# A change to a kernel

A Trainium2 kernel in Tile for eight cores. Each change is traced through the code before it is run; then its result is given, and at the end why.

## The inputs

From the reference program:

~~~python
D_MODEL = 1024
BATCH = 1
SEQ = 1024
DEPTH = 2
GRID_W = 64
CTX_LEN = 256
EPS = 1e-6
Q_BLOCK = 128
ROPE_THETA = 10000.0
F32 = jnp.float32
POOL_WINDOWS = (2, 4, 8, 16)
POOL_GROUP = D_MODEL // 8
POOL_WIDTH = POOL_GROUP * len(POOL_WINDOWS)
DIFF_HEADS = 4
DIFF_HEAD_DIM = 64
DIFF_V_DIM = 2 * DIFF_HEAD_DIM
DIFF_QK_WIDTH = DIFF_HEADS * 2 * DIFF_HEAD_DIM
DIFF_WIDTH = DIFF_HEADS * DIFF_V_DIM
AB_IN_WIDTH = POOL_WIDTH + 2 * DIFF_QK_WIDTH + DIFF_WIDTH
AB_OUT_WIDTH = POOL_WIDTH + DIFF_WIDTH
MLA_HEADS = 16
MLA_NOPE = 64
MLA_ROPE = 32
MLA_QK = MLA_NOPE + MLA_ROPE
MLA_V = 64
MLA_Q_RANK = 384
MLA_KV_RANK = 256
FFN_HIDDEN = -(-(8 * D_MODEL) // (3 * 256)) * 256
N_AB = (DEPTH + 1) // 2
N_MLA = DEPTH // 2
kernel_name = "hybrid_pool_diffattn_mla_prefix_dit"
~~~

The reference program's inputs, by name, type and shape, before any split over the cores:

~~~text
x: bfloat16 [1, 1024, 1024]
c: bfloat16 [1, 1024]
ctx: bfloat16 [1, 256, 1024]
c_ctx: bfloat16 [1024]
mod_w: bfloat16 [2, 1024, 6144]
mod_b: bfloat16 [2, 6144]
norm_mix_g: bfloat16 [2, 1024]
norm_ffn_g: bfloat16 [2, 1024]
ffn_w_gate: bfloat16 [2, 1024, 2816]
ffn_w_up: bfloat16 [2, 1024, 2816]
ffn_w_down: bfloat16 [2, 2816, 1024]
ab_w_in: bfloat16 [1, 1024, 2048]
ab_w_out: bfloat16 [1, 1024, 1024]
pool_w: bfloat16 [1, 4, 128, 128]
pool_scale: bfloat16 [1, 512]
diff_q_norm_g: bfloat16 [1, 64]
diff_k_norm_g: bfloat16 [1, 64]
diff_lam_q1: bfloat16 [1, 64]
diff_lam_k1: bfloat16 [1, 64]
diff_lam_q2: bfloat16 [1, 64]
diff_lam_k2: bfloat16 [1, 64]
diff_subln_g: bfloat16 [1, 128]
mla_w_dq: bfloat16 [1, 1024, 384]
mla_q_lat_g: bfloat16 [1, 384]
mla_w_uq: bfloat16 [1, 384, 1536]
mla_w_dkv: bfloat16 [1, 1024, 288]
mla_kv_lat_g: bfloat16 [1, 256]
mla_w_ukv: bfloat16 [1, 256, 2048]
mla_q_norm_g: bfloat16 [1, 96]
mla_k_norm_g: bfloat16 [1, 96]
mla_w_out: bfloat16 [1, 1024, 1024]
~~~

## The kernel

This version passes the check below. Parts that the changes do not touch are left out, as marked.

~~~python
import numpy as np
import concourse.bass as bass
from concourse import mybir
F32 = mybir.dt.float32
BF = mybir.dt.bfloat16
F16 = mybir.dt.float16
FR = mybir.dt.float32r
AF = mybir.ActivationFunctionType
OP = mybir.AluOpType
AX = mybir.AxisListType
ET = mybir.EngineType
DEBUG = False
DBGN = []
P = 128
EPS = 1e-6
GROUPS = [list(range(8))]
KB = 1024
def input_shard_spec():
    return {}
def _rope_tables(n_freq):
    f = (10000.0 ** (-np.arange(n_freq, dtype=np.float32) / np.float32(n_freq))).astype(np.float32)
    t = np.arange(1024)
    ang = np.concatenate([(t // 64).astype(np.float32)[:, None] * f, (t % 64).astype(np.float32)[:, None] * f], -1)
    n = 2 * n_freq
    out = np.zeros((P, 2, 10, n), np.float32)
    out[:, 0, :2] = 1.0
    out[:, 0, 2:] = np.cos(ang).reshape(8, P, n).transpose(1, 0, 2)
    out[:, 1, 2:] = np.sin(ang).reshape(8, P, n).transpose(1, 0, 2)
    return out
# ... lines 30 to 33 left out
        def full(n):
            m = np.zeros((n, n), np.float32)
            for t in range(n):
                lo, hi = max(t - w // 2, 0), min(t - w // 2 + w, n)
                m[lo:hi, t] = 1.0 / (hi - lo)
                m[t, t] -= 1.0
            return m
# ... lines 41 to 47 left out
_SZ = {F32: 4, FR: 4, BF: 2, F16: 2}
class Arena:
    def __init__(self, pool, lo, hi):
        self.pool, self.lo, self.hi, self.cur = pool, lo, hi, lo
    def t(self, shape, dt, name, bufs=1):
        n = _SZ[dt]
        for s in shape[1:]:
            n *= s
        n = (n + 31) // 32 * 32
        assert self.cur + n * bufs <= self.hi, (name, self.cur, n * bufs, self.hi)
        off = self.cur
        self.cur += n * bufs
        if bufs == 1:
            return self.pool.tile(shape, dt, name=name, tag=name, offset=off, bufs=1)
        return [self.pool.tile(shape, dt, name=f"{name}_{i}", tag=f"{name}_{i}", offset=off + i * n, bufs=1) for i in range(bufs)]
def kernel(tc, ins, outs):
    nc = tc.nc
    V, A, G, T, SY = nc.vector, nc.scalar, nc.gpsimd, nc.tensor, nc.sync
    out = outs[0]
    def dbg(name, ap):
        if DEBUG:
            d = nc.dram_tensor("dbg_" + name, list(ap.shape), ap.dtype if ap.dtype != FR else F32, kind="Internal")
            G.dma_start(out=d[tuple(slice(None) for _ in ap.shape)], in_=ap if ap.dtype != FR else ap.bitcast(F32))
            DBGN.append("dbg_" + name)
    def bc(ap, axis, n):
        u = ap.unsqueeze(axis)
        s = list(u.shape)
        s[axis] = n
        return u.to_broadcast(s)
    def allgather(pairs):
        with tc.collective(replica_groups=GROUPS, shared_outs=[d for d, _ in pairs], sems=1) as cc:
            (rv,) = cc.sems
            for d, s in pairs:
                cc.remote_dma_broadcast_einops(d, s, remote_sem=rv, repeat="R p f -> S p R f")
            cc.wait_inc(rv, 16 * len(pairs), acquire=[d for d, _ in pairs])
    def alltoall(dst, src):
        with tc.collective(replica_groups=GROUPS, shared_outs=[dst], sems=1) as cc:
            (rv,) = cc.sems
            cc.remote_dma_broadcast_einops(dst, src, remote_sem=rv, rearrange="R p S f -> S p R f")
            cc.wait_inc(rv, 16, acquire=[dst])
    def rsqrt(dst, src, scale, tmp):
        A.activation(tmp, src, AF.Ln, bias=epsc[0:src.shape[0], :], scale=scale)
        A.activation(dst, tmp, AF.Exp, scale=-0.5)
    def dep(a, b, sync=True):
        tc.add_manual_dep(a.ins, b.ins.name, mybir.DependencyInfo(
            mybir.DependencyClass.Sync if sync else mybir.DependencyClass.NoSync, mybir.DependencyReason.DATA), reason="order")
# ... lines 94 to 99 left out
    with ExitStack() as es:
        pp = es.enter_context(tc.sbuf_pool(name="pp", bufs=1))
        big = es.enter_context(tc.sbuf_pool(name="big", bufs=1))
        psp = es.enter_context(tc.psum_pool(name="psp", bufs=1))
        def bank(i, shape, dt, name):
            return psp.tile(shape, dt, name=name, tag=f"b{i}", bufs=1)
        NRING, NG = 8, 11
        RING0, WD0, LW0, C0, TOP = 0, 64 * KB, 108 * KB, 137 * KB, 196 * KB
        A.preload_act_table_set("natural_log_exp_and_others")
        ident32 = pp.tile([P, P], F32, name="ident32")
        identb = pp.tile([P, P], BF, name="identb")
        ident16 = pp.tile([P, P], F16, name="ident16")
        onesr = pp.tile([P, P], FR, name="onesr")
        epsc = pp.tile([P, 1], F32, name="epsc")
        rowsA = pp.tile([48, P], BF, name="rowsA")
        rowsB = pp.tile([96, P], BF, name="rowsB")
        SY.dma_start(out=rowsA[0:8, :], in_=ins["c"][0].rearrange("(k p) -> k p", p=P))
        A.dma_start(out=ident32[:], in_=eye_d[:, :])
        A.dma_start(out=rowsA[8:16, :], in_=ins["c_ctx"].rearrange("(k p) -> k p", p=P))
# ... lines 119 to 122 left out
        vecA = pp.tile([P, 48], F32, name="vecA")
        vecB = pp.tile([P, 96], F32, name="vecB")
        mv = pp.tile([P, 8, 4], F16, name="mv")
        modl = [pp.tile([P, 48, 2], F32, name=f"mod{l}") for l in range(2)]
        G1 = [pp.tile([P, 8, 2], F32, name=f"G1_{l}") for l in range(2)]
        G2 = [pp.tile([P, 8, 2], F32, name=f"G2_{l}") for l in range(2)]
        neglam = pp.tile([P, 1], F32, name="neglam")
        sublng = pp.tile([P, 1], F32, name="sublng")
        hT = pp.tile([P, 8, 160], F32, name="hT")
        sh1 = pp.tile([P, 8, 2], F16, name="sh1")
        shF = [pp.tile([P, 8, 2], F16, name=f"shF{l}") for l in range(2)]
        brow = pp.tile([2, 672], F16, name="brow")
        msk = pp.tile([2, 160], F32, name="msk")
        lg = pp.tile([5, P], BF, name="lg")
        def wslice(w, lo, n):
            return w[:, bass.ds(lo, n)].rearrange("(k p) f -> p k f", p=P)
# ... lines 139 to 161 left out
        def load_x(i):
            src = ins["ctx"][0] if i == 0 else ins["x"][0, (i - 1) * 256:i * 256]
            return SY.dma_start(out=xt[i][:], in_=src.rearrange("(t p) f -> p t f", p=P))
# ... lines 165 to 210 left out
        PQ = l0.t([P, 10, 320], F32, "PQ")
        qkn = l0.t([P, 10, 2, 65], F32, "qkn")
        UD = l0.t([P, 10, 2, 64], F16, "UD")
        VA = l0.t([P, 10, 129], F16, "VA")
        QT = l0.t([P, 1280], FR, "QT")
        KT = l0.t([P, 1280], FR, "KT")
# ... lines 217 to 225 left out
        def mod_mms(pm, wm, parts):
            for hf in range(2):
                for q in range(8 * parts):
                    k, hl = q // parts, q % parts
                    T.matmul(pm[:, hf * 2:hf * 2 + 2], wm[:, k, hf * 128:(hf + 1) * 128], mv[:, k, hl * 2:hl * 2 + 2],
                             start=(q == 0), stop=(q == 8 * parts - 1))
        def x_tile(t, eng):
            xti = xt[t // 2][:, t % 2, :]
            pt = bank(2 + t % 2, [P, 8, 128], BF, f"ptx{t}")
            for k in range(8):
                T.transpose(out=pt[:, k, :], in_=xti[:, k * 128:(k + 1) * 128], identity=identb[:])
            if eng is A:
                A.activation(xT[:, :, t * 128:(t + 1) * 128], pt[:], AF.Copy)
            else:
                V.tensor_copy(xT[:, :, t * 128:(t + 1) * 128], pt[:])
        def rope_tab(i, hf):
            sl = slice(hf * 32, hf * 32 + 32)
            so = slice(32 - hf * 32, 64 - hf * 32)
            G.tensor_tensor(tC[:, :, i, sl], rope0[:, 0], bc(growf[:, i, sl], 1, 10), OP.mult)
            G.tensor_tensor(tS[:, :, i, sl], rope0[:, 1], bc((ngrow if hf == 0 else growf)[:, i, so], 1, 10), OP.mult)
        def proj_tile(t):
            v = 1 if t < 2 else 0
            pj = bank(4 + t % 2, [P, 512], F32, f"pj{t}")
            for k in range(8):
                T.matmul(pj[:, 0:320], xT[:, k, t * 128:(t + 1) * 128], wp[v][:, k, :], start=(k == 0), stop=(k == 7))
            rs = rsx[:, t:t + 1] if t < 2 else mr0[:, t - 2, 4:5]
            V.scalar_tensor_tensor(PQ[:, t], pj[:, 0:320], rs, shW[:, v], op0=OP.mult, op1=OP.add)
# ... lines 253 to 266 left out
        def tr_pair(g, n):
            pt = bank(6 + n % 2, [P, 2, 2, 128], F32, f"ptq{g}")
            for b in range(2):
                for i in range(2):
                    T.transpose(out=pt[0:65, b, i, :], in_=qkn[:, 2 * g + i, b, :], identity=ident32[:])
            A.activation(KT[0:65, g * 256:(g + 1) * 256], pt[0:65, 1].rearrange("p a b -> p (a b)"), AF.Copy)
            A.activation(QT[0:65, g * 256:(g + 1) * 256], pt[0:65, 0].rearrange("p a b -> p (a b)"), AF.Copy)
# ... lines 274 to 395 left out
        PT_ = wdA.t([P, 10, 256], F16, "PT", bufs=2)
# ... lines 397 to 400 left out
        def gated(d):
            if gate[0] is not None:
                dep(d, gate[0])
            return d
# ... lines 405 to 407 left out
        def load_gu(l, c):
            o = RING0 + (c % NRING) * 8 * KB
            g_ = big.tile([P, 8, 256], BF, name=f"wg{l}_{c}", tag=f"wg{l}_{c}", offset=o, bufs=1)
            u_ = big.tile([P, 8, 256], BF, name=f"wu{l}_{c}", tag=f"wu{l}_{c}", offset=o + 4 * KB, bufs=1)
            gated(SY.dma_start(out=g_[:], in_=ins["ffn_w_gate"][l, :, c * 256:(c + 1) * 256].rearrange("(k p) f -> p k f", p=P)))
            gated(SY.dma_start(out=u_[:], in_=ins["ffn_w_up"][l, :, c * 256:(c + 1) * 256].rearrange("(k p) f -> p k f", p=P)))
            wg_t[l, c], wu_t[l, c] = g_, u_
# ... lines 415 to 447 left out
        for b in range(5):
            dst = modl[0][:, 16 + 16 * b:32 + 16 * b, :] if b < 2 else modl[1][:, 16 * (b - 2):16 * (b - 1), :]
            G.tensor_copy(dst.rearrange("p (r h) v -> p r (h v)", h=2), mrx[:, :, 4 * b:4 * b + 4])
        G.tensor_tensor(modl[0][:, 16:48, :], modl[0][:, 16:48, :], bc(vecB[:, 16:48], 2, 2), OP.add)
        G.tensor_tensor(modl[1][:], modl[1][:], bc(vecB[:, 48:96], 2, 2), OP.add)
        V.scalar_tensor_tensor(G2[0][:], modl[0][:, 32:40, :], 1.0, bc(vecA[:, 32:40], 2, 2), op0=OP.add, op1=OP.mult)
        V.scalar_tensor_tensor(G1[1][:], modl[1][:, 8:16, :], 1.0, bc(vecA[:, 24:32], 2, 2), op0=OP.add, op1=OP.mult)
        V.scalar_tensor_tensor(G2[1][:], modl[1][:, 32:40, :], 1.0, bc(vecA[:, 40:48], 2, 2), op0=OP.add, op1=OP.mult)
        V.tensor_copy(sh1[:], modl[1][:, 0:8, :])
        for l in range(2):
# ... lines 458 to 463 left out
        def nk(u):
            return 2 if u == 0 else 10
        def max_pieces(n):
            u = units[n]
            out_ = []
            for qi in range(2):
# ... lines 470 to 472 left out
                for c in range(nch):
                    def f(qi=qi, t=t, c=c, nch=nch):
                        w = min(512, w_all - c * 512)
                        sn = bank(sncnt[0] % 3, [P, 512], F32, f"sn{sncnt[0]}")
                        sncnt[0] += 1
                        T.matmul(sn[:, 0:w], QT[:, t * 128:(t + 1) * 128], KT[:, c * 512:c * 512 + w], start=True, stop=True)
                        mxt = mx_[(2 * n + qi) % 3]
                        V.reduce_max(mxt[:, c:c + 1], sn[:, 0:w], axis=AX.X)
                        if c == nch - 1:
                            V.reduce_max(mn_[n % 3][:, qi, 64:65], mxt[:, 0:nch], axis=AX.X, negate=True)
                    out_.append(f)
            return out_
        def max_tr(n):
            u = units[n]
            pm = bank(6, [P, 2, 128], F32, f"pmn{n}")
            for qi in range(2):
                T.transpose(out=pm[0:65, qi, :], in_=mn_[n % 3][:, qi, :], identity=ident32[:])
            A.activation(QT[64:65, u * 256:(u + 1) * 256], pm[64:65].rearrange("p a b -> p (a b)"), AF.Copy)
        def st_group(n, g):
            u = units[n]
            st = bank(3 + stcnt[0] % 2, [P, 2, 256], F32, f"st{stcnt[0]}")
            stcnt[0] += 1
            for j in range(2):
                i = 2 * g + j
                T.matmul(st[:, j, :], KT[:, i * 128:(i + 1) * 128], QT[:, u * 256:(u + 1) * 256], start=True, stop=True)
            A.activation(PT_[n % 2][:, 2 * g:2 * g + 2, :], st[:], AF.Exp)
        def pv_pieces(n):
            u = units[n]
            po = bank(5, [P, 2, 256], F32, f"po{n}")
            out_ = []
            for qi in range(2):
                for i in range(nk(u)):
                    def f(qi=qi, i=i):
                        T.matmul(po[:, qi, 0:129], PT_[n % 2][:, i, qi * 128:(qi + 1) * 128], VA[:, i, :], start=(i == 0), stop=(i == nk(u) - 1))
                    out_.append(f)
            def fin():
                V.reciprocal(rc_[n % 2][:].unsqueeze(2), po[:, :, 128:129])
                V.tensor_tensor(on_[n % 2][:], po[:, :, 0:128], bc(rc_[n % 2][:], 2, 128), OP.mult)
            def tr():
                pt = bank(7, [P, 2, 128], F16, f"pto{n}")
                for qi in range(2):
                    T.transpose(out=pt[:, qi, :], in_=on_[n % 2][:, qi, :], identity=ident16[:])
                if u == 0:
                    A.activation(osend[:, :, 128:160], pt[:].rearrange("p t (s f) -> p (t s) f", s=4), AF.Copy)
                else:
                    A.activation(osend[:, 2 * u - 2:2 * u, 0:128], pt[:], AF.Copy)
            return out_, fin, tr
        pw_ = {}
        def wo_mm(ms, ks):
            for m in ms:
                if m // 3 not in pw_:
                    pw_[m // 3] = bank((6, 5, 7)[m // 3], [P, 3, 160], F32, f"pwo{m // 3}")
            for k in ks:
                for m in ms:
                    T.matmul(pw_[m // 3][:, m % 3, :], wo[:, k, m * 128:(m + 1) * 128], mix[:, k, :], start=(k == 0 and m % 3 == 0),
                             stop=(k == 7), skip_group_check=True)
        def own_tokens():
            ptx = bank(0, [P, 8, 128], BF, "ptxo")
            for k in range(8):
                T.transpose(out=ptx[:, k, :], in_=xo[:, k * 128:(k + 1) * 128], identity=identb[:])
            V.tensor_copy(xTo[:, :, 0:128], ptx[:])
            ptc = bank(1, [P, 8, 128], BF, "ptco")
            for k in range(8):
                T.transpose(out=ptc[:, k, 0:32], in_=co[:, k * 128:(k + 1) * 128], identity=identb[0:32, 0:32])
            V.tensor_copy(xTo[:, :, 128:160], ptc[:, :, 0:32])
        fb = {}
        def ffn_bias(l, br, bk):
            nv = 2 if l == 0 else 1
            pb = bank(bk, [2, 2, 256], F32, f"pfb{l}")
            for i, w_ in enumerate((wg_t[l, 0], wu_t[l, 0])):
                for k in range(8):
                    T.matmul(pb[0:nv, i, :], shF[l][:, k, 0:nv], w_[:, k, :], start=(k == 0), stop=(k == 7))
            A.activation(br[:], pb[0:nv].rearrange("v a b -> v (a b)"), AF.Copy)
            fb[l] = br
        def l1_bias0():
            pb = bank(2, [2, 512], F32, "pb0")
            for k in range(8):
                T.matmul(pb[:, 0:288], sh1[:, k, :], wdkv[:, k, :], start=(k == 0), stop=(k == 7))
            V.tensor_copy(brow[:, 0:288], pb[:, 0:288])
        def l1_bias1():
            pb2 = bank(7, [2, 512], F32, "pb1")
            for k in range(8):
                T.matmul(pb2[:, 0:384], sh1[:, k, :], wdq[:, k, :], start=(k == 0), stop=(k == 7))
            V.tensor_copy(brow[:, 288:672], pb2[:, 0:384])
        def warm(n, bk, nm):
            pj = bank(bk, [P, 4, 128], F32, "warm" + nm)
            for _ in range(n):
                T.matmul(pj[:], ident16[:], bc(ident16[:], 1, 4), start=True, stop=True)
        def ffn_tiles(l, NT, ar):
            t = {}
            t["fT"] = ar.t([P, 8, NT], F16, f"fT{l}")
            t["hid"] = ar.t([P, 22, NT], F16, f"hid{l}")
            t["br"] = ar.t([2 if l == 0 else 1, 512], F16, f"br{l}")
            return t
        wd_t = {}
        stt = {}
        def load_wd(l, b):
            w_ = big.tile([P, 22, 256], BF, name=f"wd{l}_{b}", tag=f"wd{l}_{b}", offset=WD0 + b * 11 * KB, bufs=1)
            for q in range(2):
                gated(SY.dma_start(out=w_[:, q * 11:(q + 1) * 11], in_=ins["ffn_w_down"][l, q * 1408:(q + 1) * 1408, b * 256:(b + 1) * 256].rearrange("(k p) f -> p k f", p=P)))
            wd_t[l, b] = w_
        def ffn(l, NT, ar, tt, residual, filler, started, after_gu, pre_block, after_block):
            nv = 2 if NT > 128 else 1
            Gv, mod = G2[l], modl[l]
            fT, hid = tt["fT"], tt["hid"]
            hsq = ar.t([P, 8, NT], FR, f"hsqf{l}")
            hg = ar.t([P, 8, NT], F32, f"hgf{l}")
            hGf = ar.t([P, 8, NT], F16, f"hGf{l}")
            rs = ar.t([P, NT], F32, f"rsf{l}")
# ... lines 582 to 589 left out
            def gu_banks(c):
                pgu[c] = (bank(1 + c % 2, [P, 2, NT], F32, f"pg{l}_{c}"), bank(3 + c % 2, [P, 2, NT], F32, f"pu{l}_{c}"))
            ORD = [0, 3, 6, 1, 4, 7, 2, 5]
            def gu_k(c, k, src, fin):
                for w_, p_ in zip((wg_t[l, c], wu_t[l, c]), pgu[c]):
                    for i in range(2):
                        T.matmul(p_[:, i, :], w_[:, k, i * 128:(i + 1) * 128], src[:, k, :], start=(k == ORD[0] and i == 0), stop=(fin and k == ORD[7]),
                                 skip_group_check=True)
            def first(k):
                if k == ORD[0]:
                    gu_banks(0)
                T.matmul(pss[:, 0:NT], onesr[:], hsq[:, k], start=(k == ORD[0]), stop=(k == ORD[7]))
                gu_k(0, k, hGf, False)
            LAG = 3
            for n, m in enumerate(ORD):
                residual(m)
                A.activation(hsq[:, m], hT[:, m, 0:NT], AF.Square)
                if n % 2:
                    A.activation(hGf[:, m, 0:128], hT[:, m, 0:128], AF.Copy, scale=Gv[:, m, 0:1])
                else:
                    V.tensor_scalar(hGf[:, m, 0:128], hT[:, m, 0:128], Gv[:, m, 0:1], None, op0=OP.mult)
                if NT > 128:
                    G.tensor_scalar(hGf[:, m, 128:NT], hT[:, m, 128:NT], Gv[:, m, 1:2], None, op0=OP.mult)
                if n >= LAG:
                    first(ORD[n - LAG])
            for k in ORD[8 - LAG:]:
                first(k)
            filler()
            A.activation(ln[:], pss[:, 0:NT], AF.Ln, bias=epsc[:], scale=1.0 / 1024)
            if nv == 2:
                A.activation(stf[:], ln[0:2, :], AF.Exp, scale=0.5)
                V.tensor_tensor(st2[:], stf[:], msk[:], OP.mult)
            else:
                A.activation(st2[:], ln[0:1, :], AF.Exp, scale=0.5)
            A.activation(rs[:], ln[:], AF.Exp, scale=-0.5)
            for gi in range(2):
                for i in range(2):
                    o = gi * 256 + i * 128
                    T.matmul(pgu[0][gi][:, i, :], fb[l][:, o:o + 128], st2[:], start=False, stop=True, skip_group_check=True)
            for n, k in enumerate(ORD):
                V.tensor_tensor(hg[:, k], hT[:, k, 0:NT], rs[:], OP.mult)
                if n % 2:
                    A.activation(fT[:, k, 0:128], hg[:, k, 0:128], AF.Identity, scale=Gv[:, k, 0:1], bias=mod[:, 24 + k, 0:1])
                else:
                    V.tensor_scalar(fT[:, k, 0:128], hg[:, k, 0:128], Gv[:, k, 0:1], mod[:, 24 + k, 0:1], op0=OP.mult, op1=OP.add)
                if NT > 128:
                    G.tensor_scalar(fT[:, k, 128:NT], hg[:, k, 128:NT], Gv[:, k, 1:2], mod[:, 24 + k, 1:2], op0=OP.mult, op1=OP.add)
            for i in range(2):
                V.tensor_tensor(tgu[i][:], pgu[0][i][:], bc(rs[:], 1, 2), OP.mult)
            for c in range(NG):
                if c == 0:
                    g_in, u_in = tgu
                    started()
                else:
                    gu_banks(c)
                    g_in, u_in = pgu[c]
                    if c == 1:
                        for k in ORD:
                            gu_k(c, k, fT, True)
                    else:
                        for w_, p_ in ((wg_t[l, c], g_in), (wu_t[l, c], u_in)):
                            for i in range(2):
                                for k in range(8):
                                    T.matmul(p_[:, i, :], w_[:, k, i * 128:(i + 1) * 128], fT[:, k, :], start=(k == 0), stop=(k == 7))
                if c < 3:
                    load_gu(l, NRING + c)
                elif c < 7 and l == 0:
                    load_wd(l, c - 3)
                sg, gu = sg_[c % 2], gu_[c % 2]
                A.activation(sg[:], g_in[:], AF.Exp, scale=-1.0)
                A.activation(sg[:], sg[:], AF.Ln, bias=1.0)
                A.activation(sg[:], sg[:], AF.Exp, scale=-1.0)
                V.tensor_tensor(gu[:], g_in[:], sg[:], OP.mult)
                V.tensor_tensor(hid[:, 2 * c:2 * c + 2], gu[:], u_in[:], OP.mult)
            after_gu()
            wd = [wd_t[l, b] for b in range(4)]
            for b in range(4):
                pds = [bank(5 + i, [P, NT], F32, f"pd{l}_{b}_{i}") for i in range(2)]
                for i in range(2):
                    m = 2 * b + i
                    for j in range(22):
                        T.matmul(pds[i][:], wd[b][:, j, i * 128:(i + 1) * 128], hid[:, j, :], start=(j == 0), stop=(j == 21))
                    stt[m] = V.scalar_tensor_tensor(hT[:, m, 0:128], pds[i][:, 0:128], modl[l][:, 40 + m, 0:1], hT[:, m, 0:128], op0=OP.mult, op1=OP.add)
                    if NT > 128:
                        V.scalar_tensor_tensor(hT[:, m, 128:NT], pds[i][:, 128:NT], modl[l][:, 40 + m, 1:2], hT[:, m, 128:NT], op0=OP.mult, op1=OP.add)
# ... lines 675 to 679 left out
        def l1_loads():
# ... lines 681 to 690 left out
            wo1 = st1["wo1"] = big.tile([P, 8, 1024], BF, name="wo1", tag="wo1", offset=LW0, bufs=1)
# ... lines 692 to 722 left out
        def l1_lat():
            lgT, wukf, wuqf = st1["lgT"], st1["wukf"], st1["wuqf"]
            plg = bank(7, [P, 512], BF, "plg")
            T.transpose(out=plg[:, 0:5], in_=lg[:, :], identity=identb[0:5, 0:5])
            V.tensor_copy(lgT[:], plg[:, 0:5])
            for i in range(2):
                G.tensor_scalar(st1["wukf"][:, i], wukv[:, i], lgT[:, i:i + 1], None, op0=OP.mult)
            for i in range(3):
                G.tensor_scalar(st1["wuqf"][:, i], wuq[:, i], lgT[:, 2 + i:3 + i], None, op0=OP.mult)
        def l1_down_banks():
            st1["pss"] = bank(0, [P, 512], F32, "pss1")
            st1["pc"] = bank(1, [P, 2, 160], F32, "pc")
            st1["pkr"] = bank(2, [P, 512], F32, "pkr")
            st1["pq"] = bank(3, [P, 3, 128], F32, "pq")
        def l1_scale(ar, m):
            hG, hsq = st1["hG"], st1["hsq1"][m]
            V.tensor_scalar(hG[:, m, 0:128], hT[:, m, 0:128], G1[1][:, m, 0:1], None, op0=OP.mult)
            V.tensor_scalar(hG[:, m, 128:160], hT[:, m, 128:160], G1[1][:, m, 1:2], None, op0=OP.mult)
            A.activation(hsq[:], hT[:, m], AF.Square)
        def l1_down(ar, m):
            hG, hsq = st1["hG"], st1["hsq1"][m]
            if m == 0:
                l1_down_banks()
            T.matmul(st1["pss"][:, 0:160], onesr[:], hsq[:], start=(m == 0), stop=(m == 7))
            for i in range(2):
                T.matmul(st1["pc"][:, i, :], wdkv[:, m, i * 128:(i + 1) * 128], hG[:, m, :], start=(m == 0 and i == 0), stop=False, skip_group_check=True)
            T.matmul(st1["pkr"][0:32, 0:160], wdkv[:, m, 256:288], hG[:, m, :], start=(m == 0), stop=False, skip_group_check=True)
            for i in range(3):
                T.matmul(st1["pq"][:, i, :], wdq[:, m, i * 128:(i + 1) * 128], hG[:, m, 0:128], start=(m == 0 and i == 0), stop=False, skip_group_check=True)
        def after_attn0():
# ... lines 753 to 760 left out
            for g in range(2):
# ... lines 762 to 764 left out
                pss = bank(3 + g, [P, 512], F32, f"psso{g}")
                T.matmul(pss[:, 0:320], onesr[:], osq[:, s].rearrange("p a b -> p (a b)"), start=True, stop=True)
                rsqrt(ors[:, s].rearrange("p a b -> p (a b)"), pss[:, 0:320], 1.0 / 128, oln[:, s].rearrange("p a b -> p (a b)"))
                V.scalar_tensor_tensor(mix[:, 4 + 2 * g:6 + 2 * g, :], oc[:, s], sublng[:, 0:1], ors[:, s], op0=OP.mult, op1=OP.mult)
            ffn_bias(0, f0t["br"], 1)
            def res(m):
                wo_mm([m], range(4, 8))
                p_ = pw_[m // 3][:, m % 3, :]
                V.scalar_tensor_tensor(hT[:, m, 0:128], p_[:, 0:128], modl[0][:, 16 + m, 0:1], xTo[:, m, 0:128], op0=OP.mult, op1=OP.add)
                V.scalar_tensor_tensor(hT[:, m, 128:160], p_[:, 128:160], modl[0][:, 16 + m, 1:2], xTo[:, m, 128:160], op0=OP.mult, op1=OP.add)
            ffn(0, 160, ar0, f0t, res, lambda: (l1_bias0(), l1_bias1()), l1_loads, l1_lat, l1_scale, l1_down)
        NU = len(units)
        with tc.manual_schedule(engines={ET.PE, ET.Pool}):
# ... lines 778 to 781 left out
            max_tr(0)
            prev = ptr = None
            for n in range(NU):
                mp = max_pieces(n + 2) if n + 2 < NU else []
                pv, fin, tr = prev if prev else ([], None, None)
                ng = nk(units[n]) // 2
                for g in range(ng):
                    st_group(n, g)
                    last = g == ng - 1
                    if g == 0 and n + 1 < NU:
                        max_tr(n + 1)
                    if g == 0 and ptr:
                        ptr()
                    for _ in range(len(pv) if last else min(5, len(pv))):
                        pv.pop(0)()
                    if fin and not pv:
                        fin()
                        fin = None
                    for _ in range(len(mp) if last else min(1 if g == 0 else 2, len(mp))):
                        mp.pop(0)()
                ptr = tr
                prev = pv_pieces(n)
# ... lines 804 to 823 left out
        cown = ca.t([P, 2, 160], F16, "cown")
        qown = ca.t([P, 3, 128], F16, "qown")
        csq = ca.t([P, 2, 160], FR, "csq")
        qsq = ca.t([P, 3, 128], FR, "qsq")
        crs = ca.t([P, 160], F32, "crs")
        cln = ca.t([P, 160], F32, "cln")
        qrs = ca.t([P, 128], F32, "qrs")
        qln = ca.t([P, 128], F32, "qln")
        pss, pc, pkr, pq = st1["pss"], st1["pc"], st1["pkr"], st1["pq"]
        with tc.manual_schedule(engines={ET.PE}):
            A.activation(lnh[:], pss[:, 0:160], AF.Ln, bias=epsc[:], scale=1.0 / 1024)
            A.activation(std_[:], lnh[0:2, :], AF.Exp, scale=0.5)
            V.tensor_tensor(std2[:], std_[:], msk[:], OP.mult)
            A.activation(evar[:], lnh[:], AF.Exp)
            A.activation(rsk0[:], lnh[0:32, :], AF.Exp, scale=-0.5)
            V.tensor_scalar(evar[:], evar[:], EPS, None, op0=OP.mult)
            for i in range(2):
                T.matmul(pc[:, i, :], brow[:, i * 128:(i + 1) * 128], std2[:], start=False, stop=True, skip_group_check=True)
            T.matmul(pkr[0:32, 0:160], brow[:, 256:288], std2[:], start=False, stop=True, skip_group_check=True)
            for i in range(3):
                T.matmul(pq[:, i, :], brow[:, 288 + i * 128:416 + i * 128], std2[:, 0:128], start=False, stop=True, skip_group_check=True)
            A.activation(csq[:], pc[:], AF.Square)
            pcs = bank(4, [P, 512], F32, "pcs")
            for i in range(2):
                T.matmul(pcs[:, 0:160], onesr[:], csq[:, i], start=(i == 0), stop=(i == 1))
            V.tensor_tensor(krown[:], pkr[0:32, 0:160], rsk0[:], OP.mult)
            V.scalar_tensor_tensor(cln[:], pcs[:, 0:160], 1.0 / 256, evar[:], op0=OP.mult, op1=OP.add)
            A.activation(cln[:], cln[:], AF.Ln)
            A.activation(crs[:], cln[:], AF.Exp, scale=-0.5)
            V.tensor_tensor(cown[:], pc[:], bc(crs[:], 1, 2), OP.mult)
            call = cb.t([P, 8, 320], F16, "call")
            krall = cb.t([32, 8, 160], F16, "krall")
            qall = cb.t([P, 8, 384], F16, "qall")
            KN = cb.t([P, 10, 2, 97], F16, "KN")
            QN = cb.t([P, 8, 2, 97], F16, "QN")
            VA1 = kv.t([P, 10, 2, 65], F16, "VA1")
            KT1 = kv.t([P, 2, 1280], F16, "KT1")
            QT1 = kv.t([P, 2, 1024], F16, "QT1")
            mn1 = cq.t([P, 2, 97], F16, "mn1", bufs=3)
            G.memset(KN[:, :, :, 96:97], 1.0)
            G.memset(QN[:, :, :, 96:97], 0.0)
            G.memset(VA1[:, :, :, 64:65], 1.0)
            for m_ in mn1:
                G.memset(m_[:, :, 0:96], 0.0)
            G.memset(KT1[96:128], 0.0)
            G.memset(QT1[96:128], 0.0)
            A.activation(qsq[:], pq[:], AF.Square)
            pqs = bank(5, [P, 512], F32, "pqs")
            for i in range(3):
                T.matmul(pqs[:, 0:128], onesr[:], qsq[:, i], start=(i == 0), stop=(i == 2))
            V.scalar_tensor_tensor(qln[:], pqs[:, 0:128], 1.0 / 384, evar[:, 0:128], op0=OP.mult, op1=OP.add)
            A.activation(qln[:], qln[:], AF.Ln)
            A.activation(qrs[:], qln[:], AF.Exp, scale=-0.5)
            V.tensor_tensor(qown[:], pq[:], bc(qrs[:], 1, 3), OP.mult)
            with tc.collective(replica_groups=GROUPS, shared_outs=[call[:], krall[:], qall[:]], sems=2) as cc:
                r0, r1 = cc.sems
                cc.remote_dma_broadcast_einops(call[:], cown[:].rearrange("p a b -> p (a b)"), remote_sem=r0, repeat="R p f -> S p R f")
                cc.remote_dma_broadcast_einops(krall[:], krown[:], remote_sem=r0, repeat="R p f -> S p R f")
                cc.remote_dma_broadcast_einops(qall[:], qown[:].rearrange("p a b -> p (a b)"), remote_sem=r1, repeat="R p f -> S p R f")
                cc.wait_inc(r0, 32, acquire=[call[:], krall[:]])
                cc.wait_inc(r1, 16, acquire=[qall[:]])
        dbg("call", call[:])
        dbg("qall", qall[:])
        wukf, wuqf, gcol, tCq, tSq, tCk, tSk = (st1[n] for n in ("wukf", "wuqf", "gcol", "tCq", "tSq", "tCk", "tSk"))
        cv = call[:].rearrange("p r (i f) -> p r i f", i=2)
        cctx = ca.t([P, 2, 8, 32], F16, "cctx")
        krctx = ca.t([32, 8, 32], F16, "krctx")
        def ctile(t, c):
            if t < 2:
                return cctx[:, c].rearrange("p r f -> p (r f)")[:, t * 128:(t + 1) * 128]
            return cv[:, t - 2, c, 0:128]
        def krtile(t):
            if t < 2:
                return krctx[:].rearrange("p r f -> p (r f)")[:, t * 128:(t + 1) * 128]
            return krall[:, t - 2, 0:128]
        krt = ca.t([P, 10, 32], F32, "krt")
        krs = ca.t([P, 10, 32], F32, "krs")
        ssr = ca.t([P, 10], F32, "ssr")
        kr1 = ca.t([P, 10, 32], F32, "kr1")
        kr2 = ca.t([P, 10, 32], F32, "kr2")
        ssk = ca.t([P, 10, 2], F32, "ssk")
        lnk = ca.t([P, 10, 2], F32, "lnk")
        ksq_ = ca.t([P, 2, 2, 64], F32, "ksq", bufs=3)
        qs2_ = cq.t([P, 2, 2, 96], F32, "qs2", bufs=2)
        qr_ = cq.t([P, 2, 2, 32], F32, "qr", bufs=2)
        qt_ = cq.t([P, 2, 2, 2, 32], F32, "qt", bufs=2)
        ssQ = cq.t([P, 8, 2], F32, "ssQ")
        lnQ = cq.t([P, 8, 2], F32, "lnQ")
        pkv, ptk, pq4, ptq = {}, {}, {}, {}
        def k_mm(g, n):
            pk = bank(n, [P, 2, 256], F32, f"pk{g}")
            for i in range(2):
                t = 2 * g + i
                for c in range(2):
                    T.matmul(pk[:, i, :], ctile(t, c), wukf[:, c, :], start=(c == 0), stop=(c == 1))
            pkv[g] = pk[:].rearrange("p t (h d) -> p t h d", h=2)
        def k_sq(g, n):
            A.activation(ksq_[n % 3][:], pkv[g][:, :, :, 0:64], AF.Square)
            V.reduce_sum(ssk[:, 2 * g:2 * g + 2], ksq_[n % 3][:], axis=AX.X)
        def k_va(g):
            A.activation(VA1[:, 2 * g:2 * g + 2, :, 0:64], pkv[g][:, :, :, 64:128], AF.Copy)
        def k_n(g):
            s = slice(2 * g, 2 * g + 2)
            V.tensor_tensor(KN[:, s, :, 0:64], pkv[g][:, :, :, 0:64], bc(ssk[:, s], 3, 64), OP.mult)
        def k_tr(g, n):
            ptk[g] = bank(6 + n % 2, [P, 4, 128], F16, f"ptk{g}")
            for i in range(2):
                for h in range(2):
                    T.transpose(out=ptk[g][0:97, h * 2 + i, :], in_=KN[:, 2 * g + i, h, :], identity=ident16[:])
        def k_ev(g, eng):
            dst, src = KT1[0:97, :, g * 256:(g + 1) * 256], ptk[g][0:97].rearrange("p (h t) f -> p h (t f)", h=2)
            if eng is V:
                V.tensor_scalar(dst, src, gcol[:, 0:1], None, op0=OP.mult)
            else:
                A.activation(dst, src, AF.Copy, scale=gcol[:, 0:1])
        qv = qall[:].rearrange("p r (i f) -> p r i f", i=3)
        def q_mm(g, bk):
            pq2 = bank(bk, [P, 2, 256], F32, f"pq2{g}")
            for i in range(2):
                for c in range(3):
                    T.matmul(pq2[:, i, 0:192], qv[:, 2 * g + i, c, :], wuqf[:, c, :], start=(c == 0), stop=(c == 2))
            pq4[g] = pq2[:, :, 0:192].rearrange("p t (h d) -> p t h d", h=2)
        def q_sq(g):
            s = slice(2 * g, 2 * g + 2)
            qs2, qr, qt = qs2_[g % 2], qr_[g % 2], qt_[g % 2]
            A.activation(qr[:], pq4[g][:, :, :, 64:96], AF.Copy)
            qg = A.activation(qs2[:], pq4[g], AF.Square)
            st1.setdefault("qgate", qg)
            G.tensor_tensor(qt[:, 0], qr[:], bc(tCq[:, s], 2, 2), OP.mult)
            G.tensor_tensor(qt[:, 1, :, :, 0:16], qr[:, :, :, 16:32], bc(tSq[:, s, 0:16], 2, 2), OP.mult)
            G.tensor_tensor(qt[:, 1, :, :, 16:32], qr[:, :, :, 0:16], bc(tSq[:, s, 16:32], 2, 2), OP.mult)
            G.tensor_tensor(qt[:, 0], qt[:, 0], qt[:, 1], OP.add)
        def q_red(g):
            s = slice(2 * g, 2 * g + 2)
            V.reduce_sum(ssQ[:, s], qs2_[g % 2][:], axis=AX.X)
            rsqrt(ssQ[:, s], ssQ[:, s], 1.0 / 96, lnQ[:, s])
        def q_n(g):
            s = slice(2 * g, 2 * g + 2)
            V.tensor_tensor(QN[:, s, :, 0:64], pq4[g][:, :, :, 0:64], bc(ssQ[:, s], 3, 64), OP.mult)
            V.tensor_tensor(QN[:, s, :, 64:96], qt_[g % 2][:, 0], bc(ssQ[:, s], 3, 32), OP.mult)
        def q_tr(g):
            pt = bank(6, [P, 4, 128], F16, f"ptq1{g}")
            for i in range(2):
                for h in range(2):
                    T.transpose(out=pt[0:97, h * 2 + i, :], in_=QN[:, 2 * g + i, h, :], identity=ident16[:])
            A.activation(QT1[0:97, :, g * 256:(g + 1) * 256], pt[0:97].rearrange("p (h t) f -> p h (t f)", h=2), AF.Copy)
        def q_rest(g):
            q_mm(g, 7)
            q_sq(g)
            q_red(g)
            q_n(g)
        with tc.manual_schedule(engines={ET.PE, ET.Activation, ET.DVE, ET.Pool}):
            warm(10, 7, "k")
            A.activation(krctx[:], krall[:, :, 128:160], AF.Copy)
            V.tensor_copy(cctx[:], cv[:, :, :, 128:160].rearrange("p r i f -> p i r f"))
            pk2 = bank(5, [P, 10, 32], F32, "pk2")
            k_mm(1, 0)
            for t in [2, 3, 4, 5, 6, 7, 8, 9, 0, 1]:
                T.matmul(pk2[:, t, :], krtile(t), ident16[0:32, 0:32], start=True, stop=True)
            k_mm(2, 1)
            k_mm(3, 2)
            k_mm(4, 3)
            k_mm(0, 4)
            k_sq(1, 0)
            A.activation(krs[:], pk2[:], AF.Square)
            A.activation(krt[:], pk2[:], AF.Copy)
            V.reduce_sum(ssr[:], krs[:], axis=AX.X)
            k_sq(2, 1)
            k_va(1)
            k_sq(3, 2)
            k_sq(4, 0)
            k_sq(0, 1)
            V.tensor_tensor(ssk[:], ssk[:], bc(ssr[:], 2, 2), OP.add)
            rsqrt(ssk[:], ssk[:], 1.0 / 96, lnk[:])
            G.tensor_tensor(kr2[:, :, 0:16], krt[:, :, 16:32], tSk[:, :, 0:16], OP.mult)
            G.tensor_tensor(kr2[:, :, 16:32], krt[:, :, 0:16], tSk[:, :, 16:32], OP.mult)
            V.tensor_tensor(kr1[:], krt[:], tCk[:], OP.mult)
            G.tensor_tensor(kr1[:], kr1[:], kr2[:], OP.add)
            for h in range(2):
                G.tensor_tensor(KN[:, :, h, 64:96], kr1[:], bc(ssk[:, :, h], 2, 32), OP.mult)
            k_va(2)
            order = (1, 2, 3, 4, 0)
            for g in order:
                k_n(g)
            q_mm(0, 0)
            q_sq(0)
            for n, g in enumerate(order):
                k_tr(g, n)
                if n == 2:
                    q_red(0)
                    q_n(0)
                k_ev(g, V if n in (1, 4) else A)
                if n < 3:
                    k_va((3, 4, 0)[n])
            q_tr(0)
        gate[0] = st1["qgate"]
        for c in range(NRING):
            load_gu(1, c)
        for b in range(4):
            load_wd(1, b)
        dbg("KT1", KT1[:])
        dbg("QT1", QT1[:])
        dbg("VA1", VA1[:])
        at = Arena(big, C0, C0 + 20 * KB)
        osend1 = at.t([P, 8, 128], F16, "osend1")
        orecv1 = at.t([P, 8, 128], F16, "orecv1")
        PT1 = at.t([P, 10, 2, 128], F16, "PT1", bufs=2)
        mx1 = at.t([P, 2, 3], F32, "mx1", bufs=3)
        on1 = at.t([P, 2, 64], F16, "on1", bufs=2)
        rc1 = at.t([P, 2], F32, "rc1", bufs=2)
        cnt = [0, 0]
        def mx_pieces(t):
            out_ = []
            for h in range(2):
                for c in range(2):
                    def f(h=h, c=c):
                        sn = bank(cnt[0] % 3, [P, 512], F32, f"s1n{cnt[0]}")
                        cnt[0] += 1
                        T.matmul(sn[:], QT1[:, h, t * 128:(t + 1) * 128], KT1[:, h, c * 512:(c + 1) * 512], start=True, stop=True)
                        V.reduce_max(mx1[t % 3][:, h, c:c + 1], sn[:], axis=AX.X)
                    out_.append(f)
            def f2():
                sn = bank(cnt[0] % 3, [P, 2, 256], F32, f"s1n{cnt[0]}")
                cnt[0] += 1
                for h in range(2):
                    T.matmul(sn[:, h, :], QT1[:, h, t * 128:(t + 1) * 128], KT1[:, h, 1024:1280], start=True, stop=True)
                V.reduce_max(mx1[t % 3][:, :, 2:3], sn[:], axis=AX.X)
                V.reduce_max(mn1[t % 3][:, :, 96:97], mx1[t % 3][:], axis=AX.X, negate=True)
            out_.append(f2)
            return out_
        def mx_tr(t):
            pm = bank(6, [P, 2, 128], F16, f"p1mn{t}")
            for h in range(2):
                T.transpose(out=pm[0:97, h, :], in_=mn1[t % 3][:, h, :], identity=ident16[:])
            A.activation(QT1[96:97, :, t * 128:(t + 1) * 128], pm[96:97], AF.Copy)
        def st1_group(t, g):
            st = bank(3 + cnt[1] % 2, [P, 2, 2, 128], F32, f"s1t{cnt[1]}")
            cnt[1] += 1
            for j in range(2):
                for h in range(2):
                    i = 2 * g + j
                    T.matmul(st[:, j, h, :], KT1[:, h, i * 128:(i + 1) * 128], QT1[:, h, t * 128:(t + 1) * 128], start=True, stop=True)
            A.activation(PT1[t % 2][:, 2 * g:2 * g + 2], st[:], AF.Exp)
        def pv1_pieces(t):
            po = bank(5, [P, 2, 256], F32, f"p1o{t}")
            out_ = []
            for h in range(2):
                for i in range(10):
                    def f(h=h, i=i):
                        T.matmul(po[:, h, 0:65], PT1[t % 2][:, i, h, :], VA1[:, i, h, :], start=(i == 0), stop=(i == 9))
                    out_.append(f)
            def fin():
                V.reciprocal(rc1[t % 2][:].unsqueeze(2), po[:, :, 64:65])
                V.tensor_tensor(on1[t % 2][:], po[:, :, 0:64], bc(rc1[t % 2][:], 2, 64), OP.mult)
            def tr():
                pt = bank(7, [P, 128], F16, f"p1to{t}")
                T.transpose(out=pt[:], in_=on1[t % 2][:].rearrange("p h d -> p (h d)"), identity=ident16[:])
                A.activation(osend1[:, t, :], pt[:], AF.Copy)
            return out_, fin, tr
        fo = {}
        def finish_block(ar, m):
            gi, h = m // 2, m % 2
            if h == 0:
                fo[gi] = (bank(7 if gi % 2 else 0, [P, 256], F32, f"pfo{gi}"), ar.t([P, 256], BF, f"fo{gi}"), ar.t([P, 8, 256], BF, f"fr{gi}"))
            po, f_, fr = fo[gi]
            hs = slice(h * 128, h * 128 + 128)
            T.transpose(out=po[:, hs], in_=hT[:, m, 0:128], identity=ident32[:])
            if gi == 3:
                A.activation(f_[:, hs], po[:, hs], AF.Copy)
            elif h == 1:
                A.activation(f_[:], po[:], AF.Copy)
            if h == 1:
                allgather([(fr[:], f_[:])])
            if m == 4:
                dep(store(0), stt[4])
            elif h == 1 and m > 1:
                store(gi)
        def store(g):
            return SY.dma_start(out=out[0, :, g * 256:g * 256 + 256].rearrange("(r p) f -> p r f", p=P), in_=fo[g][2][:])
        def after_attn1():
            ar1 = Arena(big, C0 + 4 * KB, TOP)
            f1t = ffn_tiles(1, 128, ar1)
            ffn_bias(1, f1t["br"], 1)
            warm(2, 2, "a")
            def res(m):
                p_ = bank((6, 5, 7)[m // 3], [P, 128], F32, f"pw1{m}")
                for k in range(8):
                    T.matmul(p_[:], st1["wo1"][:, k, m * 128:(m + 1) * 128], orecv1[:, k, :], start=(k == 0), stop=(k == 7))
                V.scalar_tensor_tensor(hT[:, m, 0:128], p_[:], modl[1][:, 16 + m, 0:1], hT[:, m, 0:128], op0=OP.mult, op1=OP.add)
            ffn(1, 128, ar1, f1t, res, lambda: warm(6, 7, "b"), lambda: None, lambda: None, lambda ar, m: None, finish_block)
        with tc.manual_schedule(engines={ET.PE}):
            for f in mx_pieces(0):
                f()
            q_rest(1)
            for f in mx_pieces(1):
                f()
            q_tr(1)
            mx_tr(0)
            prev = ptr = None
            for t in range(8):
                mp = mx_pieces(t + 2) if t + 2 < 8 else []
                pv, fin, tr = prev if prev else ([], None, None)
                for g in range(5):
                    st1_group(t, g)
                    if t < 2 and g == 1:
                        q_rest(t + 2)
                    if t < 2 and g == 4:
                        q_tr(t + 2)
                    if g == 0 and t + 1 < 8:
                        mx_tr(t + 1)
                    if g == 0 and ptr:
                        ptr()
                    for _ in range(min(5, len(pv))):
                        pv.pop(0)()
                    if fin and not pv:
                        fin()
                        fin = None
                    if mp:
                        mp.pop(0)()
                ptr = tr
                prev = pv1_pieces(t)
            pv, fin, tr = prev
            ptr()
            for f in pv:
                f()
            fin()
            tr()
            alltoall(orecv1[:], osend1[:])
            after_attn1()
        dbg("orecv1", orecv1[:])
~~~

## The check

Each version is built for the chip and then run in the instruction-level simulator with its race detector on. The run must end, and the outputs must be finite and agree with the reference within bounds. A version can fail by a data race, a semaphore race, a deadlock, NaN or inf, wrong values, a read of memory that it has not written, or a refusal by the build. The simulator fills memory that was never written with NaN and refuses most reads of bytes that still belong to an earlier tile. Tile gives a tile its slot at its first write; tiles of one tag take their slots in the order in which the code first writes them, while other ready work may be reordered; a deadlock over slots is found when the kernel is built.

## Change 1, to the kernel above

~~~diff
--- before.py
+++ after.py
@@ -554,10 +554,12 @@
             for k in range(8):
                 T.matmul(pb2[:, 0:384], sh1[:, k, :], wdq[:, k, :], start=(k == 0), stop=(k == 7))
             V.tensor_copy(brow[:, 288:672], pb2[:, 0:384])
-        def warm(n, bk, nm):
+        def warm(n, bk, nm, after=None):
             pj = bank(bk, [P, 4, 128], F32, "warm" + nm)
-            for _ in range(n):
-                T.matmul(pj[:], ident16[:], bc(ident16[:], 1, 4), start=True, stop=True)
+            for i in range(n):
+                w_ = T.matmul(pj[:], ident16[:], bc(ident16[:], 1, 4), start=True, stop=True)
+                if after is not None and i == 0:
+                    dep(w_, after)
         def ffn_tiles(l, NT, ar):
             t = {}
             t["fT"] = ar.t([P, 8, NT], F16, f"fT{l}")
@@ -874,7 +876,8 @@
             V.scalar_tensor_tensor(qln[:], pqs[:, 0:128], 1.0 / 384, evar[:, 0:128], op0=OP.mult, op1=OP.add)
             A.activation(qln[:], qln[:], AF.Ln)
             A.activation(qrs[:], qln[:], AF.Exp, scale=-0.5)
-            V.tensor_tensor(qown[:], pq[:], bc(qrs[:], 1, 3), OP.mult)
+            qo = V.tensor_tensor(qown[:], pq[:], bc(qrs[:], 1, 3), OP.mult)
+            warm(6, 6, "j")
             with tc.collective(replica_groups=GROUPS, shared_outs=[call[:], krall[:], qall[:]], sems=2) as cc:
                 r0, r1 = cc.sems
                 cc.remote_dma_broadcast_einops(call[:], cown[:].rearrange("p a b -> p (a b)"), remote_sem=r0, repeat="R p f -> S p R f")
@@ -926,7 +929,7 @@
             s = slice(2 * g, 2 * g + 2)
             V.tensor_tensor(KN[:, s, :, 0:64], pkv[g][:, :, :, 0:64], bc(ssk[:, s], 3, 64), OP.mult)
         def k_tr(g, n):
-            ptk[g] = bank(6 + n % 2, [P, 4, 128], F16, f"ptk{g}")
+            ptk[g] = bank(6 - n % 2, [P, 4, 128], F16, f"ptk{g}")
             for i in range(2):
                 for h in range(2):
                     T.transpose(out=ptk[g][0:97, h * 2 + i, :], in_=KN[:, 2 * g + i, h, :], identity=ident16[:])
@@ -973,7 +976,7 @@
             q_red(g)
             q_n(g)
         with tc.manual_schedule(engines={ET.PE, ET.Activation, ET.DVE, ET.Pool}):
-            warm(10, 7, "k")
+            warm(9, 4, "k", qo)
             A.activation(krctx[:], krall[:, :, 128:160], AF.Copy)
             V.tensor_copy(cctx[:], cv[:, :, :, 128:160].rearrange("p r i f -> p i r f"))
             pk2 = bank(5, [P, 10, 32], F32, "pk2")
@@ -984,38 +987,44 @@
             k_mm(3, 2)
             k_mm(4, 3)
             k_mm(0, 4)
+            q_mm(0, 7)
+            warm(5, 6, "l")
             k_sq(1, 0)
             A.activation(krs[:], pk2[:], AF.Square)
             A.activation(krt[:], pk2[:], AF.Copy)
             V.reduce_sum(ssr[:], krs[:], axis=AX.X)
+            G.tensor_tensor(kr2[:, :, 0:16], krt[:, :, 16:32], tSk[:, :, 0:16], OP.mult)
+            G.tensor_tensor(kr2[:, :, 16:32], krt[:, :, 0:16], tSk[:, :, 16:32], OP.mult)
             k_sq(2, 1)
-            k_va(1)
+            V.tensor_tensor(kr1[:], krt[:], tCk[:], OP.mult)
             k_sq(3, 2)
+            V.tensor_tensor(kr1[:], kr1[:], kr2[:], OP.add)
             k_sq(4, 0)
             k_sq(0, 1)
             V.tensor_tensor(ssk[:], ssk[:], bc(ssr[:], 2, 2), OP.add)
+            q_sq(0)
             rsqrt(ssk[:], ssk[:], 1.0 / 96, lnk[:])
-            G.tensor_tensor(kr2[:, :, 0:16], krt[:, :, 16:32], tSk[:, :, 0:16], OP.mult)
-            G.tensor_tensor(kr2[:, :, 16:32], krt[:, :, 0:16], tSk[:, :, 16:32], OP.mult)
-            V.tensor_tensor(kr1[:], krt[:], tCk[:], OP.mult)
-            G.tensor_tensor(kr1[:], kr1[:], kr2[:], OP.add)
-            for h in range(2):
-                G.tensor_tensor(KN[:, :, h, 64:96], kr1[:], bc(ssk[:, :, h], 2, 32), OP.mult)
-            k_va(2)
+            q_red(0)
+            G.tensor_tensor(KN[:, :, 0, 64:96], kr1[:], bc(ssk[:, :, 0], 2, 32), OP.mult)
+            k_n(1)
+            V.tensor_tensor(KN[:, :, 1, 64:96], kr1[:], bc(ssk[:, :, 1], 2, 32), OP.mult)
             order = (1, 2, 3, 4, 0)
-            for g in order:
+            for g in order[1:]:
                 k_n(g)
-            q_mm(0, 0)
-            q_sq(0)
+                if g == 3:
+                    q_n(0)
+            k_va(1)
             for n, g in enumerate(order):
                 k_tr(g, n)
+                k_ev(g, V if n in (1, 4) else A)
                 if n == 2:
-                    q_red(0)
-                    q_n(0)
-                k_ev(g, V if n in (1, 4) else A)
-                if n < 3:
-                    k_va((3, 4, 0)[n])
-            q_tr(0)
+                    warm(1, 0, "m")
+                    q_tr(0)
+                if n in (0, 1):
+                    k_va((2, 3)[n])
+                warm(1, 0, f"n{n}")
+            k_va(4)
+            k_va(0)
         gate[0] = st1["qgate"]
         for c in range(NRING):
             load_gu(1, c)
@@ -1074,7 +1083,8 @@
                     out_.append(f)
             def fin():
                 V.reciprocal(rc1[t % 2][:].unsqueeze(2), po[:, :, 64:65])
-                V.tensor_tensor(on1[t % 2][:], po[:, :, 0:64], bc(rc1[t % 2][:], 2, 64), OP.mult)
+                for h in range(2):
+                    A.activation(on1[t % 2][:, h], po[:, h, 0:64], AF.Copy, scale=rc1[t % 2][:, h:h + 1])
             def tr():
                 pt = bank(7, [P, 128], F16, f"p1to{t}")
                 T.transpose(out=pt[:], in_=on1[t % 2][:].rearrange("p h d -> p (h d)"), identity=ident16[:])
@@ -1112,16 +1122,18 @@
                 V.scalar_tensor_tensor(hT[:, m, 0:128], p_[:], modl[1][:, 16 + m, 0:1], hT[:, m, 0:128], op0=OP.mult, op1=OP.add)
             ffn(1, 128, ar1, f1t, res, lambda: warm(6, 7, "b"), lambda: None, lambda: None, lambda ar, m: None, finish_block)
         with tc.manual_schedule(engines={ET.PE}):
-            for f in mx_pieces(0):
+            for n, f in enumerate(mx_pieces(0)):
                 f()
+                if n < 3:
+                    warm(1, 3, f"o{n}")
             q_rest(1)
-            for f in mx_pieces(1):
-                f()
+            mx_tr(0)
             q_tr(1)
-            mx_tr(0)
             prev = ptr = None
             for t in range(8):
                 mp = mx_pieces(t + 2) if t + 2 < 8 else []
+                if t == 0:
+                    mp = mx_pieces(1) + mp
                 pv, fin, tr = prev if prev else ([], None, None)
                 for g in range(5):
                     st1_group(t, g)
@@ -1129,8 +1141,10 @@
                         q_rest(t + 2)
                     if t < 2 and g == 4:
                         q_tr(t + 2)
-                    if g == 0 and t + 1 < 8:
+                    if g == (3 if t == 0 else 0) and t + 1 < 8:
                         mx_tr(t + 1)
+                    if t == 0 and mp:
+                        mp.pop(0)()
                     if g == 0 and ptr:
                         ptr()
                     for _ in range(min(5, len(pv))):
~~~

### Trace

1. The diff, hunk by hunk.
 - `warm` gains `after`; its first matmul may get `dep(w_, after)`.
 - `qo` names the `qown` multiply; `warm(6, 6, "j")` is added on bank 6.
 - `k_tr` moves from banks 6/7 to `6 - n % 2`, banks 6/5.
 - The K section: warm k moves to bank 4 and waits for `qo`. `q_mm(0, 7)` and warm l (bank 6) come early. The `kr2`/`kr1`/`KN`/`k_n`/`q_*` order changes, with two operations moved from Pool to Vector. `k_va` comes later, and warm m and n0..n4 use bank 0.
 - `fin` in `pv1_pieces`: one Vector multiply becomes two ScalarE copies with a scale operand.
 - Attention head: warm o0..o2 on bank 3, `mx_tr(0)` before `q_tr(1)`, `mx_pieces(1)` merged into trip t=0.
 - `mx_tr(1)` moves to g=3, with an extra pop at t=0.

2. `warm`. Could `dep(w_, qo)` point the wrong way or close a cycle? `dep(d, gate[0])` in `gated` makes the first argument wait for the second, so the matmul waits for `qo`. `qo` reads `pq` and `qrs`, both produced by matmuls earlier than warm k in PE order. There is no path from warm k back to `qo`. The handles of Vector and ScalarE instructions are already used with `.ins` (`stt[m]`, `qgate`). For a matmul handle this is the first printed use, a small unknown. Operands are the existing `ident16` and its 4-fold broadcast: 512 fp32 columns, one bank.

3. Warm j on bank 6. The printed earlier users of tag `b6` are `pwo0` and `pd0_*_1`, read by Vector residual operations that precede it in code and need nothing later. Nothing reads the warm tile, so neither stale data nor `has_written` bits can matter. Bank 4 for warm k follows `pcs`, whose reader is the `cln` multiply, and `cln` comes before `qo` in the data flow or beside it. The bank is then reused by `k_mm(0, 4)`, ordered after on the PE.

4. PSUM holders of the K section, in PE order.
 - pk1 bank 0, pk2 (the k-rope tile) bank 5, pk2 of group 2 bank 1, group 3 bank 2, group 4 bank 3, group 0 bank 4, pq2_0 bank 7, warm l bank 6.
 - All eight banks are held, one tile each. The two names coincide: `pk2 = bank(5, ..., "pk2")` and `f"pk{g}"` with g=2, but that pair existed unchanged in the passing kernel, on different tags.
 - Bank 7's earlier tiles `pb1` and `plg` are read by Vector copies before this section.

5. The loop over `order = (1, 2, 3, 4, 0)`.
 - n=0: `ptk1` bank 6 after warm l. `k_ev` on ScalarE, `k_va(2)`, then warm n0 on bank 0.
 - Question: does warm n0 write bank 0 while `pk1` still has a reader to come? Its readers are `k_sq(1)`, `k_n(1)` and `k_va(1)`; the last is issued before the loop. Nothing later names `pkv[1]`, so the slot frees.
 - n=1: `ptk2` bank 5. The readers of the rope tile are `krs` and `krt`, both early on ScalarE. `k_ev` on Vector.
 - n=2: `ptk3` bank 6 waits for `k_ev(1)`; then warm m, then `q_tr(0)` on bank 6, which waits for `k_ev(3)`, a ScalarE instruction issued before the `q_tr` copy.
 - n=3: bank 5 after the Vector `k_ev(2)`. n=4: bank 6 after the `q_tr(0)` copy; `k_ev(0)` on Vector.
 - Each wait points to an instruction earlier in its own engine's fixed order.

6. Fixed orders on ScalarE, Vector and Pool: do they form a cycle?
 - ScalarE: krctx, square 1, krs, krt, squares 2, 3, 4, 0, `qr`, `qs2`, Ln/Exp of `ssk`, Ln/Exp of `ssQ`, `k_va(1)`, loop.
 - Vector: cctx, sum 1, `ssr`, sum 2, `kr1` multiply, sum 3, `kr1` add, sums 4 and 0, `ssk` add, `ssQ` sum, `k_n(1)`, KN head 1, `k_n(2)`, `k_n(3)`, `q_n(0)`, `k_n(4)`, `k_n(0)`.
 - Pool: two `kr2` products, four `qt` operations, KN head 0.
 - `kr1` add needs `kr2`, which needs `krt`. The `ssk` Ln needs the `ssk` add, which needs square 0, earlier on ScalarE. The `ssQ` sum needs `qs2`, which ScalarE issues before the `ssk` Ln. Square 4 reuses `ksq_[0]` after sum 1; square 0 reuses slot 1 after sum 2. `q_n(0)` needs `qt`, which needs `qr`. The graph is acyclic.

7. Bytes read in that section. `k_n(1)` follows `rsqrt(ssk)`. `k_tr` reads `KN[..., 0:97]`: 0:64 from `k_n`, 64:96 from Pool for head 0 and Vector for head 1, 96 from the old memset. All writers precede the loop in code. Pool and Vector writes into `KN` touch disjoint columns. `q_tr(0)` reads `QN` after `q_n(0)`, with column 96 set by memset. Pool operands `krt`, `tSk`, `kr1` and `ssk` are SBUF, satisfying the rule in the Trainium skill's PSUM page that GpSimd cannot touch PSUM.

8. `gate[0]` is still the `qs2` square of group 0, now earlier. Could weight loads arrive over live bytes? The `load_gu` calls still come after the section in code, so dependence on tiles that overlap their offsets is unchanged; the gate only adds a wait. The section's late `k_va` reads are PSUM.

9. `fin`. `on1[:, h]` is [P, 64] fp16 in SBUF, `po[:, h, 0:64]` is PSUM fp32, and scale is a [P, 1] fp32 operand. ScalarE may read PSUM, and the Trainium skill's ScalarE page allows a [128, 1] scale operand; `k_ev` uses the same Copy form. Does ScalarE reading bank 5 meet the Vector reciprocal on it? The copies consume `rc1`, the reciprocal's output, so they come after it. Then `tr` transposes the complete `on1`, both halves written.

10. Attention head. The five `mx_pieces(0)` use banks 0, 1, 2, 0, 1. Bank 0 was last a warm tile; banks 1 and 2 wait for `k_va(2)` and `k_va(3)`. Warm o0 on bank 3 waits for `k_va(4)`, issued at the end of the K section. `st1_group` reuses banks 3 and 4 after the warms and `k_va(0)`. `mx_tr(0)` needs `mn1[0]` from the fifth piece, done. `VA1` is first read at t=1.

11. Trip t=0: `mp` has 10 pieces, two popped per g.
 - g=0: pieces 0, 1 of tile 1. g=1: 2, 3. g=2: the final `f2` of tile 1 and the first of tile 2. g=3: `mx_tr(1)` is called before its pops, after `f2` filled `mn1[1]`. g=3 and g=4 finish tile 2's remaining four.
 - Tile 1 lies in group 0 of `QT1`, tile 2 (columns 256:384) in group 1, from `q_tr(1)` before the loop.
 - t=1, g=0: `st1_group(1, 0)` reads row 96 already replaced; `mx_tr(2)` follows all of tile 2. mx tile 3 writes `mn1[0]` after `mx_tr(0)`.
 - t=2: tile 4 from `q_tr(2)` at t=0, g=4. t=7: `mp` empty, no `mx_tr`.
 - Bank 6 goes `mx_tr(1)`, then `q_tr(2)` at g=4; each copy is fed only by its own transposes.

12. Weighing. The riskiest new access is warm n0 on bank 0 over `pk1`; `k_va(1)` placed before the loop closes it. The moved `mx_tr(1)` is closed by `f2` at g=2. No printed line gives a missing writer, a cycle or an illegal operand. What remains is the matmul handle in `dep` and unseen code. The forecast is a pass.

Verdict before the run: it passes the check (chance of passing: 85 in 100).

### Result

The version passed the check.

## Why change 1 passed

A near version deadlocked:

~~~text
concourse.bass_interp.DeadlockException: Deadlock detected!
Tile ptq10_2473 (needed by I-2474, InstMatmult from kernel.py::971) is waiting for a slot of tag 'b6' of pool 'psp' (bufs=1); all of that tag's slots are held by ptk3_2466.
Tile wd1_2_2539 (needed by I-2540, InstDMACopy from kernel.py::574) is waiting for a slot of tag 'wd1_2' (without tag= or offset=, a tile's tag is its name) of pool 'big' (bufs=1); live tiles on the bytes of that tag's free slots: qall_2285.
[cut]
~~~

From that version to this one:

~~~diff
--- before.py
+++ after.py
@@ -1017,8 +1017,8 @@
             for n, g in enumerate(order):
                 k_tr(g, n)
+                k_ev(g, V if n in (1, 4) else A)
                 if n == 2:
                     warm(1, 0, "m")
                     q_tr(0)
-                k_ev(g, V if n in (1, 4) else A)
                 if n in (0, 1):
                     k_va((2, 3)[n])
~~~

The tightest point is bank 6 at `n == 2`. `k_tr(3, 2)` takes `bank(6 - n % 2, ...)`, so `ptk3` holds tag `b6`, and `q_tr(0)` in the same trip takes `bank(6, ...)` for `ptq10`. With `bufs=1` the second tile gets its slot at its first transpose, after the last reader of `ptk3`. That reader is `k_ev(3, A)`, since 2 is not in `(1, 4)`.

The section fixes the PE and Activation orders with `tc.manual_schedule`. In the passing text `k_ev` stands before `if n == 2:`, so ScalarE evacuates `ptk3`, the slot frees, the transposes run, and the copy into `QT1` follows.

The near version has `k_ev` after `q_tr(0)`. The transpose then waits for `k_ev(3)`, which stands on ScalarE behind the `QT1` copy, which waits for the transposes. The message names this pair: `ptq10_2473`, needed by I-2474, waits for `b6`, held by `ptk3_2466`. The second line, `wd1_2` over `qall`, is likely a consequence: `qall` still has readers in the later `q_mm` calls behind the stuck PE.

The slot rule comes from the stated check and the message; the fixed orders come from the code.

On a chip. No chip run of this version is shown, and a pass in the simulator leaves that open.

The trace in hindsight. The forecast was right. Step 5 decided it: `q_tr(0)` on bank 6 waits for `k_ev(3)`, issued before the `q_tr` copy on ScalarE. The near run confirms that edge.

Step 3 is false: "The printed earlier users of tag `b6` are `pwo0` and `pd0_*_1`, read by Vector residual operations". `tr_pair` (`bank(6 + n % 2, ...)`) and `max_tr` (`bank(6, ...)`) are printed too, and ScalarE reads theirs. Step 4 is short likewise: bank 7 also held `pto` tiles and `pwo2`. Step 2 is loose where it says that `pq` and `qrs` are "both produced by matmuls": `qrs` is written by a ScalarE Exp, which depends on the `pqs` matmuls through `qln`. None of these slips changes the result.

Step 12 ranks warm n0 over `pk1` as riskiest; the near run broke at bank 6 in trip n=2 instead. The pass settles the doubt about a matmul handle in `dep`.

To carry over. When two tiles of one single-buffer PSUM tag are written in the same trip under a manual schedule, check that the last reader of the first is issued before the reader of the second on their common engine.
